# A change to a kernel

A Trainium2 kernel in Tile. Each change is traced through the code before it is run; then its result is given, and at the end why.

## The inputs

From the reference program:

~~~python
D_MODEL = 1024
BATCH = 1
SEQ = 2048
DEPTH = 1
DEC_BATCH = 1
DEC_SEQ = 64
PAST_LEN = 512
CHUNK = 64
LEFT_CHUNKS = 8
WINDOW_ROWS = LEFT_CHUNKS * CHUNK
BAND = (LEFT_CHUNKS + 1) * CHUNK
D_MIX = D_MODEL
W_A = D_MIX // 2
H_A = 8
DH_A = W_A // H_A
W_B = D_MIX - W_A
H_B = 4
DK_B = W_B // H_B
DV_B = W_B // H_B
REL_CLIP = 128
GLA_BLOCK = 16
EPS = 1e-6
ATTN_SCALE = DH_A ** -0.5
NEG_INF = -1e30
N_IN = 4 * W_A + 4 * W_B
SPLITS = [W_A, 2 * W_A, 3 * W_A, 4 * W_A, 4 * W_A + W_B, 4 * W_A + 2 * W_B, 4 * W_A + 3 * W_B]
kernel_name = 'hymba_chunkattn_hgrn2_stream_step'
_drawn_inputs = setup_inputs
def setup_inputs(seed: int = 0) -> dict:
    key = jax.random.key(seed)
    ks = jax.random.split(key, 12)
    f32 = jnp.float32
    R = min(WINDOW_ROWS, PAST_LEN)
    return {
        'x_prompt': jax.random.normal(ks[0], (BATCH, SEQ, D_MODEL), f32),
        'x_sample': jax.random.normal(ks[1], (DEC_BATCH, DEC_SEQ, D_MODEL), f32),
        'cache_attn_k': jax.random.normal(ks[2], (DEPTH, DEC_BATCH, R, H_A, DH_A), f32),
        'cache_attn_v': jax.random.normal(ks[3], (DEPTH, DEC_BATCH, R, H_A, DH_A), f32),
        'state_hgrn': 0.5 * jax.random.normal(ks[4], (DEPTH, DEC_BATCH, H_B, DK_B, DV_B), f32),
        'ln_in_g': 1.0 + 0.02 * jax.random.normal(ks[5], (DEPTH, D_MODEL), f32),
        'w_in': jax.random.normal(ks[6], (DEPTH, D_MODEL, N_IN), f32) * D_MODEL ** -0.5,
        'rel_bias': 0.1 * jax.random.normal(ks[7], (DEPTH, H_A, 2 * REL_CLIP + 1), f32),
        'lb_gamma': 0.1 * jax.random.normal(ks[8], (DEPTH + 1, W_B), f32),
        'hg_norm_g': 1.0 + 0.02 * jax.random.normal(ks[9], (DEPTH, H_B, DV_B), f32),
        'w_out': jax.random.normal(ks[10], (DEPTH, D_MIX, D_MODEL), f32) * D_MIX ** -0.5,
        'ln_f_g': 1.0 + 0.02 * jax.random.normal(ks[11], (D_MODEL,), f32),
    }
def setup_inputs(seed=0):
    import zlib
    import numpy as np
    out = dict(_drawn_inputs(seed))
    spreads = {}
    factors = {'cache_attn_k': 2.909, 'rel_bias': 8.0, 'hg_norm_g': 7.435, 'ln_f_g': 2.821}
    for name, (base, spread) in spreads.items():
        noise = np.random.default_rng([zlib.crc32(name.encode()), seed]).standard_normal(out[name].shape)
        drawn = base * np.exp(spread * noise) if base else spread * noise
        out[name] = __import__('jax').numpy.asarray(drawn.astype(out[name].dtype))
    for name, factor in factors.items():
        out[name] = (out[name] * factor).astype(out[name].dtype)
    return out
~~~

## The kernel

This version passes the check below. Parts that the changes do not touch are left out, as marked.

~~~python
from contextlib import ExitStack
import concourse.bass as bass
import concourse.tile as tile
from concourse import mybir
from concourse.masks import make_identity
from concourse._compat import with_exitstack
F32 = mybir.dt.float32
F32R = mybir.dt.float32r
U32 = mybir.dt.uint32
AF = mybir.ActivationFunctionType
ALU = mybir.AluOpType
ENG = mybir.EngineType
PSUM = bass.MemoryType.PSUM
DRAM = bass.MemoryType.DRAM
P = 128
D = 1024
KT = D // P
SEQ = 2048
DEC = 64
WIN = 512
NPAIR = 4
NHB = 4
EPS = 1e-6
WBUFS = 4
RAWB = 2
XNB = 3
PRB = 4
VTB = 3
BIG = 1e30
NEVER = 1e30
QUEUE = 800.0
SUPER = [
# ... lines 33 to 37 left out
NMAX = 576
JOBS = [[(k, g) for g in range(4) for k in ("hf", "hq", "hi", "hg", "pg", "pq", "pk", "pv")] for _ in SUPER]
JOBS[-1][-12:] = [("hf", 3), ("hq", 3), ("pv", 2), ("pq", 2), ("pk", 2), ("hi", 3), ("hg", 3), ("pg", 2), ("pv", 3),
                  ("pq", 3), ("pk", 3), ("pg", 3)]
class Plan:
    def __init__(self):
        self.now = 0.0
        self.free = {"A": 0.0, "D": 0.0, "P": 0.0, "S": 0.0}
        self.threads = []
        self.count = 0
        self.stuck = 0
    def spawn(self, gen, prio=1):
        self.count += 1
        th = [prio, self.count, gen, None]
        self.threads.append(th)
        self.threads.sort(key=lambda t: t[:2])
        return th
    def _ready(self, want):
        if want is None:
            return True
        if callable(want):
            return want()
        return self._when(want) <= self.now
    def _when(self, want):
        if isinstance(want, tuple):
            return max(want[1], self.free[want[0]] - QUEUE)
        if isinstance(want, Tok):
            return want.when()
        return want
# ... lines 67 to 84 left out
    def skip(self):
        times = [self._when(th[3]) for th in self.threads if th[3] is not None and not callable(th[3])]
        times = [t for t in times if t < NEVER]
        self.stuck = 0 if times else self.stuck + 1
        assert self.stuck < 1000, "no thread can go on"
        self.now = max(self.now, min(times)) if times else self.now + 100.0
    def main(self, gen):
        for want in gen:
            self.pump()
            while not self._ready(want):
                if not self.pump() and not self._ready(want):
                    if not callable(want):
                        times = [self._when(th[3]) for th in self.threads if th[3] is not None and not callable(th[3])]
                        self.now = min(times + [self._when(want)])
                    else:
                        self.skip()
    def drain(self):
        while self.threads:
            if not self.pump():
                self.skip()
    def mm(self, n, slow=False):
        self.now += 10.0 + 1.66 * n if slow else 12.0 + n / 2.37
    def pe(self):
        return self.now + 400.0
    def _on(self, e, ns, t):
        start = max(self.now, self.free[e], t)
        self.free[e] = start + ns
        return start + ns + 150.0
    def act(self, n, t=0.0):
        return self._on("A", 150.0 + 0.87 * n, t)
    def dve(self, n, t=0.0):
        return self._on("D", 150.0 + 1.05 * n, t)
    def pool(self, n, t=0.0):
        return self._on("P", 300.0 + 1.6 * n, t)
    def dma(self, kbytes, t=0.0):
        start = max(self.now, self.free["S"], t)
        self.free["S"] = start + kbytes * 2.8
        return self.free["S"] + 3500.0
class Tok:
    def __init__(self, plan, n):
        self.plan = plan
        self.at = [0.0] * n
    @property
    def n(self):
        return sum(t <= self.plan.now for t in self.at)
    def when(self):
        return min(self.at) if self.at else NEVER
    def take(self):
        self.at.remove(min(self.at))
    def get(self):
        while not self.n:
            yield self
        self.take()
    def put(self, k=1, t=0.0):
        self.at += [t] * k
@with_exitstack
def hymba_step(
# ... lines 142 to 147 left out
    state_in,
    ln_in_g,
    w_in,
    rel_rev,
# ... lines 152 to 163 left out
):
# ... lines 165 to 169 left out
    sp = nc.sync
    act.preload_act_table_set("natural_log_exp_and_others")
    ctx.enter_context(tc.manual_schedule(engines={ENG.PE, ENG.Activation, ENG.DVE, ENG.Pool, ENG.SP}))
    cst = ctx.enter_context(tc.tile_pool(name="cst", bufs=1))
    wk = ctx.enter_context(tc.tile_pool(name="wk", bufs=2))
    dr = ctx.enter_context(tc.tile_pool(name="dr", bufs=1, space=DRAM))
    ps = ctx.enter_context(tc.tile_pool(name="ps", bufs=2, space=PSUM))
    C = Plan()
    uid = [0]
    def T(pool_, shape, dt, tag, **kw):
        uid[0] += 1
        return pool_.tile(list(shape), dt, tag=tag, name=f"{tag}_{uid[0]}", **kw)
    def psum(tag, shape=(P, 512), bufs=1):
        return T(ps, shape, F32, tag, bufs=bufs)
    def acc_ps():
        return psum("acc", bufs=2)
    def s_ps():
        return psum("s", (P, 2, 512))
    def tr_ps():
        return psum("tr", bufs=2)
    def f32(ap):
        return ap.bitcast(F32)
    def f32r(ap):
        return ap.bitcast(F32R)
    def mm(out, w, x, n, slow=False, **kw):
        pe.matmul(out, w, x, **kw)
        C.mm(n, slow)
    def transpose(out, x, idn):
        pe.transpose(out, x, idn)
        C.now += 110.0
    tk = {k: Tok(C, n) for k, n in dict(acc=2, s_ps=1, tr=2, pv=1, g=1, pr=PRB, ph=2, sig=2, vT=VTB, mixa=2,
                                     w=WBUFS, raw=RAWB, xn=XNB, kv0=1, kv1=1, rec=1, sga=2, bias0=1, bias1=1, gf=1, gi=1, gg=1,
                                     ck=1, slot=4, x4=0, x5=0).items()}
    ident = T(cst, [P, P], F32, "ident")
    make_identity(nc, ident)
    ones = T(cst, [P, P], F32R, "ones")
    mask = T(cst, [P, P], U32, "mask")
    eps_t = T(cst, [P, 1], F32, "eps")
# ... lines 208 to 214 left out
    st_p = [None] * NHB
    have = set()
    def constants():
        pool.memset(eps_t, EPS)
        pool.memset(one_t, 1.0)
        maskf = asb[:, 0]
        pool.memset(maskf, 1.0)
        dve.tensor_copy(ones, maskf)
        pool.affine_select(out=maskf, in_=maskf, pattern=[[1, P]], compare_op=ALU.is_ge, fill=0.0,
                           base=0, channel_multiplier=-1)
        dve.tensor_copy(mask, maskf)
        pool.memset(reset, 1.0)
        pool.memset(reset.rearrange("p (b t) -> p b t", t=32)[:, :, 0:1], 0.0)
        pool.memset(asb, 0.0)
    def forget_bounds():
        lmx = T(cst, [P, NHB], F32, "lmx")
        le = T(cst, [P, 2, NHB], F32, "le")
        dve.tensor_tensor(lmx, lbg[:, 0], lbg[:, 1], ALU.max)
        for i in range(2):
            dve.tensor_sub(le[:, i], lbg[:, i], lmx)
        t = C.dve(300)
        yield lambda: "r1" in have
        act.activation(le, le, AF.Exp)
        t = C.act(8, t)
        yield lambda: "s1" in have
        dve.tensor_add(lmx, le[:, 0], le[:, 1])
        dve.reciprocal(lmx, lmx)
        dve.tensor_mul(lb, le[:, 0], lmx)
        dve.tensor_scalar(oml, lb, -1.0, 1.0, ALU.mult, ALU.add)
        C.dve(400, t)
        have.add("bounds")
    mixd = [T(dr, [8, P, b[1]], F32, f"mixd{i}") for i, b in enumerate(SUPER)]
    carry = [[T(dr, [P, 4, 512], F32, f"carry{s}_{p}") for p in range(NPAIR)] for s in range(len(SUPER) - 1)]
    biasd = [T(dr, [P, 2, 640], F32, f"biasd{p}") for p in range(NPAIR)]
    wd = [T(dr, [P, 2, KT, P], F32, f"wd{nt}") for nt in range(32)]
    wod = [T(dr, [P, 2, 4, 512], F32, f"wod{i}") for i in range(7)]
    pa = ctx.enter_context(tc.tile_pool(name="pa", bufs=1))
    px = ctx.enter_context(tc.tile_pool(name="px", bufs=1))
    stkG = ExitStack()
    pg = stkG.enter_context(tc.tile_pool(name="pg", bufs=1, side="right"))
    g_in = T(px, [P, D], F32, "gin")
    xh = T(px, [P, KT, NMAX], F32R, "xh")
    xl = T(px, [P, KT, NMAX], F32R, "xl")
    def w_pair():
        return T(px, [P, 2, KT, P], F32R, "w", bufs=WBUFS)
    def raw_tile():
        return T(px, [P, KT, P], F32, "wraw", bufs=RAWB)
    def rstd_of(ss, rows, n):
        r = T(wk, [P, 1], F32, "rstd", bufs=4)
        act.activation(r[:rows], ss[:rows], AF.Ln, bias=eps_t[:rows], scale=1.0 / n)
        act.activation(r[:rows], r[:rows], AF.Exp, scale=-0.5)
        return r
    def x_rows(sb, c, rows):
        if c < WIN:
            tok = SUPER[sb][0] + c
            return x_prompt[tok : tok + rows, :]
        return x_sample[:rows, :]
    x_there = {}
    x_left = {(-1, 0): True, (-1, 1): True}
    def x_tile(sb, half, c, here=None, gain=None):
        off, bn = SUPER[sb][3][half]
        rows = min(P, off + bn - c)
        if here is None:
            yield from tk["xn"].get()
            xn = T(px, [P, D], F32, "xn", bufs=XNB)
            sp.dma_start(xn[:rows], x_rows(sb, c, rows))
            t = C.dma(512)
        else:
            xn, t = here
        if half and not sb:
            yield lambda: x_there.get((0, 0, 0), (0, 0))[0] == 4
        yield "A", t
        yield from tk["ck"].get()
        junk = T(wk, [P, D], mybir.dt.bfloat16, "ck", bufs=1)
        ss = T(wk, [P, 1], F32, "ss", bufs=4)
        act.activation(junk[:rows], xn[:rows], AF.Square, accum_out=ss[:rows])
        r = rstd_of(ss, rows, D)
        tk["ck"].put()
        t = C.act(1700, t)
        have.add(f"r{c // P}")
        if not sb:
            yield lambda: "gain" in have and (not half or x_there.get((0, 0, 1), (0, 0))[0] == 4)
        g = g_in[:rows] if gain is None else gain
        cut = (slice(0, 512), slice(512, D)) if not sb else (slice(0, D),)
        ends = []
        for k0 in (0, 4):
            if k0 == 0 or not sb:
                c_ = cut[k0 // 4]
                yield "D", t
                dve.scalar_tensor_tensor(xn[:rows, c_], xn[:rows, c_], r[:rows], g[:, c_], ALU.mult, ALU.mult)
                t = C.dve(c_.stop - c_.start + 20, t)
                if k0:
                    have.add(f"s{c // P}")
            yield lambda: x_left.get((sb - 1, half), False)
            yield t
            tags = ("g", "tr") if sb else ("tr", "pv", "g")
            while not any(tk[x].n for x in tags):
                some = [tk[x].when() for x in tags]
                yield min(some) if min(some) < NEVER else C.now + 150.0
            tag = [x for x in tags if tk[x].n][0]
            tk[tag].take()
            pt = psum(tag, bufs={"g": 1, "pv": 1}.get(tag, 2))
            for kt in range(k0, k0 + 4):
                transpose(pt[:, (kt - k0) * P : (kt - k0) * P + rows], xn[:rows, kt * P : (kt + 1) * P],
                          ident[:rows, :rows])
            ends.append((k0, tag, pt, C.pe()))
            if k0 and here is None:
                tk["xn"].put(1, C.pe())
            C.spawn(x_split(sb, half, c, rows, *ends[-1]), 0 if sb or half else -1)
    def x_split(sb, half, c, rows, k0, tag, pt, t):
        yield "A", t
        src = pt.rearrange("p (j t) -> p j t", t=P)[:, :, :rows]
        dh = xh[:, k0 : k0 + 4, c : c + rows]
        dl = xl[:, k0 : k0 + 4, c : c + rows]
        act.copy(dh, src)
        t = C.act(512, t)
        there(sb, half, k0, 0, t)
        yield "D", t
        dve.tensor_sub(dl, src, f32(dh))
        t = C.dve(512, t)
        tk[tag].put(1, t)
        there(sb, half, k0, 1, t)
    def there(sb, half, k0, part, t):
        for key in ((sb, half, part), (sb, half, part, k0)):
            n, last = x_there.get(key, (0, 0.0))
            x_there[key] = (n + 1, max(last, t))
    def x_ready(sb, half, part, k0):
        tiles = (SUPER[sb][3][half][1] + P - 1) // P
        n, t = x_there.get((sb, half, part, k0), (0, 0.0))
        return n == tiles and t <= C.now
    order = []
    feature = dict(hf=20, hq=16, hi=24, hg=28, pg=12, pq=0, pk=4, pv=8)
    for sb, jobs in enumerate(JOBS):
        order += [(sb, feature[k] + g) for k, g in jobs]
    w_at = {}
    raws = {}
    def weights():
        for j, (sb, nt) in enumerate(order):
            if sb:
                yield lambda: j - 1 in w_at
                yield from tk["w"].get()
                w = w_pair()
                sp.dma_start(f32(w), wd[nt])
                t = C.dma(1024)
                w_at[j] = (w, t, t)
                continue
            if j in raws:
                raw, t, tok = raws.pop(j)
            else:
                yield from tk["raw"].get()
                raw = raw_tile()
                sp.dma_start(raw, w_in[nt].rearrange("p (k n) -> p k n", k=KT))
                t, tok = C.dma(512), "raw"
            C.spawn(w_split(j, nt, raw, t, tok), 2)
    def w_split(j, nt, raw, t, tok):
        yield "P", t
        yield lambda: j == 0 or j - 1 in w_at
        yield from tk["w"].get()
        w = w_pair()
        if j < 3:
            pool.tensor_copy(w[:, 0], raw)
            t = C.pool(700, t)
        else:
            dve.tensor_copy(w[:, 0], raw)
            t = C.dve(540, t)
        th = t
        yield "P", t
        for k in range(0, KT, 2):
            pool.tensor_sub(w[:, 1, k : k + 2], raw[:, k : k + 2], f32(w[:, 0, k : k + 2]))
            t = C.pool(320, t)
            if k == 0:
                w_at[j] = (w, th, t + 2500.0)
            if k < KT - 2:
                yield "P", t - 300.0
        if tok:
            tk[tok].put()
        yield t
        sp.dma_start(wd[nt], f32(w))
        C.dma(1024)
    def out_weights():
        for a in range(4):
            for tag in ("raw", "raw", "xn", "xn"):
                yield from tk[tag].get()
            r0, r1 = (raw_tile().rearrange("p k n -> p (k n)") for _ in range(2))
            stage = [T(px, [P, D], F32, "xn", bufs=XNB) for _ in range(2)]
            sp.dma_start(r0, w_out[a * P : (a + 1) * P, :])
            sp.dma_start(r1, w_out[(a + 4) * P : (a + 5) * P, :])
            yield "A", C.dma(1024)
            b11, b12, b21, b22 = r0[:, :512], r0[:, 512:], r1[:, :512], r1[:, 512:]
            state = dict(n=0, t=C.now)
            cols = [slice(c, c + 256) for c in (0, 256)]
            def split(i, src):
# ... lines 407 to 409 left out
                for c in cols:
                    yield "A", t
                    act.copy(f32r(st[:, c]), src[:, c])
                    t = C.act(256, t)
                    yield "P", t
# ... lines 415 to 419 left out
            def minus(out, x, y):
                for c in cols:
                    yield "P", state["t"]
                    pool.tensor_sub(out[:, c], x[:, c], y[:, c])
                    state["t"] = C.pool(320, state["t"])
# ... lines 425 to 436 left out
                yield from split(i, src)
            for tag, n in (("raw", 2), ("xn", 2)):
                tk[tag].put(n, C.now + 4000.0)
            yield C.now + 6000.0
    def project(j, ranges, evac, close=True, ready=None):
        yield lambda: j in w_at
        w, th, tl = w_at[j]
        yield th
        if ready:
            yield lambda: ready(0, 0)
        for off, bn in ranges:
            yield from tk["acc"].get()
            acc = acc_ps()
            n = 0
            for i, (wi, x) in enumerate(((0, xh), (0, xl), (1, xh))):
                if i == 2:
                    yield tl
                for kt in range(KT):
                    if ready and i < 2 and kt % 4 == 0:
                        yield lambda: ready(i, kt)
                    mm(acc[:, :bn], w[:, wi, kt, :], x[:, kt, off : off + bn], bn,
                       start=(kt == 0 and i == 0), stop=(kt == KT - 1 and i == 2))
                    n += 1
                    if n % 2 == 0:
                        yield None
            C.spawn(evac(acc[:, :bn], off, bn, C.pe()), 0)
        if close:
            tk["w"].put(1, C.pe())
    def silu_to(dst, tok=None):
        def ev(acc, off, bn, t):
            if tok:
                yield lambda: tok()
            yield from tk["sig"].get()
            yield "A", t
# ... lines 471 to 482 left out
    QW = 704
    ql = T(pa, [P, 2, QW], F32R, "ql")
    def split_k(src, kd, c0, n, t):
        c = slice(c0, c0 + n)
        for h in range(2):
            act.copy(kd[own[h], h, c], src[own[h]])
            t = C.act(n, t)
            yield "D", t
            dve.tensor_sub(kd[own[1 - h], h, c], src[own[h]], f32(kd[own[h], h, c]))
            t = C.dve(n, t)
            if h == 0:
                yield "A", t - 300.0
    def split_v(src, v, t0, nt, rows, t):
        s4 = src.rearrange("p t (h d) -> p t h d", h=2)
        dh = v[:rows, t0 : t0 + nt, 0::3, :]
        act.copy(dh, s4)
        t = C.act(nt * P, t)
        yield "D", t
        dve.tensor_sub(v[:rows, t0 : t0 + nt, 1:3, :], s4, f32(dh))
        return C.dve(nt * P, t)
    def rows_out(src, out, cols, t):
        rows = src.shape[0]
        sp.dma_start(out[:rows, cols].rearrange("p (a j) -> p a j", a=4), src.rearrange("p (a j) -> p a j", a=4))
        return C.dma(rows)
    def new_rows(src, off, bn, p, out_p, out_s, tok, t):
        full = bn // P
        segs = [(a, b, rows, out) for a, b, rows, out in ((0, full, P, out_p), (full, full + 1, bn - full * P, out_s))
                if rows and out is not None]
        if not segs:
            tok.put(1, t)
            return
# ... lines 514 to 516 left out
        for a, b, rows, out in segs:
# ... lines 518 to 521 left out
        for a, b, rows, out in segs:
            s3 = pt[:rows, a * P : b * P].rearrange("p (t d) -> p t d", d=P)
            yield from tk["sig"].get()
            yield "D", t
            st = T(wk, [P, 512], F32, "sig", bufs=2).rearrange("p (t d) -> p t d", d=P)
            dve.tensor_copy(st[:rows, : b - a], s3)
            t = C.dve((b - a) * P)
            yield t
# ... lines 530 to 537 left out
    def split_rows(src, v, h, t0, nt, rows, t):
        s = src.rearrange("p (h a t j) -> p h a t j", h=2, a=2, t=nt)[:, h]
        hi, lo = (v[:rows, h, t0 : t0 + nt, x, :].rearrange("p t (a j) -> p a t j", a=2) for x in (h, 1 - h))
        act.copy(hi, s)
        t = C.act(nt * 64 + 80, t)
        yield "D", t
        dve.tensor_sub(lo, s, f32(hi))
        return C.dve(nt * 64 + 30, t)
    def turn_blocks(dst, src, bn):
        full = bn // P * P
        if full:
            dve.transpose(dst[:, :full].rearrange("p (b t j) -> p t b j", b=4, j=32),
                          src[:, :full].rearrange("p (t b j) -> p t b j", b=4, j=32))
        if bn > full:
            dve.transpose(dst[:, full:bn], src[:, full:bn])
        return C.dve(bn + 60)
    def turn_rows(tile_, bn, t):
# ... lines 555 to 557 left out
        if bn > full:
            parts.append((full, bn - full, (bn - full) // 32))
        backs = []
        for c, n, nb in parts:
            uid[0] += 1
            room = dr.tile([nb * 32, 4, n // nb], F32, tag=f"way{uid[0]}", name=f"way{uid[0]}")
            to = room.rearrange("(b i) a x -> a i b x", b=nb)
            for a in range(4):
                sp.dma_start(to[a], tile_[32 * a : 32 * a + 32, c : c + n].rearrange("p (b x) -> p b x", b=nb))
            backs.append((tile_[: nb * 32, c : c + 4 * (n // nb)], room, C.dma(n / 2)))
        for d, room, t in backs:
            yield t
# ... lines 570 to 575 left out
    def turn_windows():
        sp.dma_start(wind, bass.AP(rel_rev.tensor, P - 1, [[383, 2 * NPAIR], [-1, P], [1, 256]]))
        C.dma(1024)
# ... lines 579 to 611 left out
        d.sb, d.p = sb, p
# ... lines 613 to 723 left out
        def all_in():
            if last and p == NPAIR - 1 and d.v_n[1] == d.k_n[1] == d.q_n[1] == n:
                have.add("projected")
        def got_all(k):
            all_in()
            if not last and (d.k_n if k else d.v_n)[1] == n:
                yield (d.k_t if k else d.v_t)[1] + 500.0
                cd = carry[sb][p]
                if k:
                    sp.dma_start(cd[:, 0:2, :], f32(d.kd[:, :, WIN : 2 * WIN]))
                else:
                    sp.dma_start(cd[:, 2:4, :], f32(d.v[:, :, 4:8]).rearrange("p h t s d -> p h (t s d)"))
                C.dma(512)
        d.sg_t = None
        d.sg_n = 0
        def sg():
            if d.sg is None:
                d.sg = T(pa, [P, NMAX], F32, "sga", bufs=2)
            return d.sg
        def sga_free():
            if d.sg is None and d.sg_t is None:
                if tk["sga"].n == 0:
                    return False
                tk["sga"].take()
                d.sg_t = True
            return True
# ... lines 750 to 754 left out
        def ev_g(acc, off, bn, t):
            yield from gate(acc, off, bn, t)
            d.sg_n += bn
# ... lines 758 to 787 left out
    def softmax_exp(s, nm, nk, out, t):
        sm = T(wk, [P, 1], F32, "sm", bufs=4)
        act.activation(s[:, :nk], s[:, :nk], AF.Exp, bias=nm[:, 0:1], scale=-1.0, accum_out=sm)
        t = C.act(nk + 300, t)
        yield "D", t
        dve.reciprocal(sm, sm)
        dve.tensor_scalar(s[:, :nk], s[:, :nk], sm, None, ALU.mult)
        t = C.dve(0.55 * nk + 150, t)
        out.append((s, t))
    def vcols(v, t, h, rows):
        return (v[:rows, h, t] if v is room["v"] else v[:rows, t, 2 * h : 2 * h + 2, :]).rearrange("p s d -> p (s d)")
    def split_p(pt, ph, krows, wid, t):
        act.copy(ph[:krows, 0, :wid], pt[:krows, :wid])
        t = C.act(wid, t)
        yield "D", t
        dve.tensor_sub(ph[:krows, 1, :wid], pt[:krows, :wid], f32(ph[:krows, 0, :wid]))
        return C.dve(wid, t)
# ... lines 805 to 830 left out
    def finish_pv(h, pv, mix, qn, t):
        hs, ls = own[h], own[1 - h]
        act.copy(mix[hs, :qn], pv[ls, 0, :qn])
        t = C.act(qn, t)
        yield "D", t
        for i in range(2):
            dve.tensor_add(mix[hs, :qn], mix[hs, :qn], pv[hs, i, :qn])
            t = C.dve(qn, t)
        return t
    def attend(d, g0, h, prs, mixes, before, mine):
# ... lines 841 to 844 left out
        yield max(prs[0][0][1], prs[1][0][1]) + 300.0
        def piece(kt, b):
            pr = prs[b][0][0]
            nk = min(5, b0 + b + 1) * P
            first = b0 + b + 1 - nk // P
            return (pr, (kt - first) * P, b * P)
# ... lines 851 to 901 left out
        sb, p = d.sb, d.p
# ... lines 903 to 927 left out
    def mix_out(d, mix, g0, n, t, last):
        yield lambda: d.sg_n >= g0 + n
        yield "P", t
        pool.tensor_mul(mix[:, :n], mix[:, :n], d.sg[:, g0 : g0 + n])
        t = C.pool(n + 50, t)
        if last:
            tk["sga"].put()
        yield t
        sp.dma_start(mixd[d.sb][d.p, :, g0 : g0 + n], mix[:, :n])
        tk["mixa"].put()
        done_a[d.sb] = done_a.get(d.sb, 0) + n
# ... lines 939 to 1049 left out
        r.sb, r.h = sb, h
# ... lines 1051 to 1053 left out
        def front():
            if r.front is None:
                if tk["gf"].n == 0:
                    return False
                tk["gf"].take()
                r.front = True
                r.qs = T(pg, [P, NMAX], F32, "gq")
                r.kk = T(pg, [P, NMAX], F32, "gk")
                r.bc = T(pg, [P, NMAX], F32, "gb")
            return True
# ... lines 1064 to 1107 left out
        def ifree():
            if r.gi is None:
                if tk["gi"].n == 0:
                    return False
                tk["gi"].take()
                r.gi = True
                r.iv = T(pg, [P, 5 * P], F32, "gi")
            return True
        def qd():
            return r.qs
        r.gg = None
        def gfree():
            if r.gg is None:
                if tk["gg"].n == 0:
                    return False
                tk["gg"].take()
                r.gg = True
                r.sg = T(pg, [P, NMAX], F32, "gg")
            return True
        def sgd():
            return r.sg
        def counted(ev, name):
            def run(acc, off, bn, t):
                yield from ev(acc, off, bn, t)
                setattr(r, name, getattr(r, name) + bn)
                r.t = max(r.t, C.now + 900.0)
            return run
        return r, dict(f=ev_f, q=counted(silu_to(qd, front), "q_n"), i=ev_i, g=counted(silu_to(sgd, gfree), "g_n"))
    def recurrence(r):
        sb, h = r.sb, r.h
        t0, n, blocks = SUPER[sb][:3]
        for bi, (off, bn) in enumerate(blocks):
            lastb = bi == len(blocks) - 1
            yield lambda: r.f_n >= off + bn and r.q_n >= off + bn
            yield r.t
            yield from tk["rec"].get()
            yield from rec_block(r, off, bn, lastb)
            tk["rec"].put()
        tk["gi"].put()
    def rec_block(r, off, bn, lastb):
        sb, h = r.sb, r.h
# ... lines 1149 to 1153 left out
        def tmp(tag, dt=F32):
            return T(pg, [P, 512], dt, tag)
        def v3(t):
            return t[:, :bn].rearrange("p (b t) -> p b t", t=32)
# ... lines 1158 to 1189 left out
        E = v3(eb)[:, :, 31]
# ... lines 1191 to 1218 left out
        A = asb
        def bank():
            return psum("g").rearrange("p (c t) -> p c t", t=P)
        def merged():
            if nprc:
                yield slice(0, nprc), P
            if bn % P:
                yield slice(nprc, nprc + 1), DEC
# ... lines 1227 to 1283 left out
        before = []
        S = None if t0 + off == 0 else st_p[h]
        outs = []
        for i, (cc, nbk, smp) in enumerate(chunks):
# ... lines 1288 to 1306 left out
            S = new
# ... lines 1308 to 1359 left out
    NPROD = 7
    ADDS = [[(0, 0)], [(0, 0)], [], [(0, 1), (1, 1)], [], [(0, 1)], [(1, 0)]]
# ... lines 1362 to 1372 left out
    def ready_rows(sb):
        n = SUPER[sb][1]
        return done_a.get(sb, 0) >= NPAIR * n and all(done_g.get((sb, h), 0) >= n for h in range(NHB))
    def residual():
        rooms = (("xn",), ("bias0", "bias1"), ("x4", "pr", "pr"), ("x5", "sga"))
        def free(tags):
            return (all(tk[t].n for t in tags) and (tags[0] == "xn" or "scores" in have)
                    and (tags[0] != "x4" or tk["pr"].n > 2))
# ... lines 1381 to 1392 left out
    def last_bias():
        return T(wk, [P, 2, 640], F32, "bias", bufs=1).rearrange("p a c -> p (a c)")[:, :D]
    def load_residual(res, src, rows):
        l, r, _, x = res
        if x is not None:
            sp.dma_start(x[:rows], src)
        else:
            sp.dma_start(l[:rows], src[:, :512])
            sp.dma_start(r[:rows], src[:, 512:])
        return C.dma(512 * rows / P)
    def out_load(i):
        sb, c = pairs[i]
# ... lines 1405 to 1470 left out
            (pool if e == "P" else dve).tensor_sub(m[1][:, c], src[:, c], f32(m[0][:, c]))
# ... lines 1472 to 1491 left out
    def sample_load():
        yield lambda: ready_rows(1) and ready_rows(len(SUPER) - 1)
        yield from tk["pr"].get()
        mr = T(wk, [P, 640], F32, "pr", bufs=PRB)[:, : 8 * DEC].rearrange("p (k t) -> p k t", t=DEC)
        sp.dma_start(mr, mixd[1][:, :, WIN : WIN + DEC].rearrange("f p t -> p f t"))
        rows_at["s"] = (mr, C.dma(256))
        r = yield from residual()
        tx = load_residual(r, x_rows(1, WIN, DEC), DEC)
        outp["s"] = dict(res=[r], t=[tx], left=[[2, 2]], b0={}, first=set(), rows=DEC, y=[y_sample])
# ... lines 1501 to 1515 left out
    def out_bank():
        tags = ("acc", "g", "tr", "pv")
        late = done_a.get(len(SUPER) - 1, 0) >= NPAIR * WIN
        while True:
            late = done_a.get(len(SUPER) - 1, 0) >= NPAIR * WIN
            some = tags if late else tags[:2]
            if any(tk[x].n for x in some):
                break
            yield min((tk[x] for x in some), key=Tok.when)
        tag = [x for x in some if tk[x].n][0]
        tk[tag].take()
        return tag, psum(tag, bufs={"g": 1, "pv": 1}.get(tag, 2))
# ... lines 1528 to 1537 left out
        for kt in range(4):
# ... lines 1539 to 1545 left out
    def out_add(o, tile_, half, part, t, e="D"):
# ... lines 1547 to 1559 left out
        if o["left"][tile_][half] == 0:
            C.spawn(out_norm(o, tile_, half, t), 0)
        return t
    def out_adds(i, k, bank, t):
        o = outp[i]
        u = reset if i % 2 else asb.rearrange("p c t -> p (c t)")
        if k == 0:
            yield lambda: i < 2 or outp[i - 2]["u"] == 4
            yield "A", t
            act.copy(u, bank[1])
            o["u"] = 1
            C.act(512, t)
        elif k in (2, 4):
            yield lambda: o["u"] == k // 2
            yield "D", t
# ... lines 1575 to 1579 left out
        for tile_, half in ADDS[k]:
# ... lines 1581 to 1587 left out
                t = yield from out_add(o, tile_, half, u, t, "P")
            o["u"] = 4
    def out_norm(o, tile_, half, t):
        rows = o["rows"]
        x = o["res"][tile_]
        end = o is outp.get(len(pairs) - 1)
        yield "A", t
        yield from tk["ck"].get()
# ... lines 1596 to 1599 left out
        tk["ck"].put()
        if tile_ not in o["first"]:
            o["first"].add(tile_)
            b0 = T(wk, [P, 1], F32, "b0", bufs=4)
            yield "D", t
            dve.tensor_scalar(b0[:rows], ss[:rows], 1.0 / D, EPS, ALU.mult, ALU.add)
            C.dve(10, t)
            o["b0"][tile_] = b0
# ... lines 1608 to 1613 left out
        y = o["y"][tile_]
        if x[3] is not None and not end:
            yield "D", t
            dve.scalar_tensor_tensor(x[3][:rows], x[3][:rows], r[:rows], g_in[:rows], ALU.mult, ALU.mult)
            t = C.dve(1070, t)
            yield t
            sp.dma_start(y, x[3][:rows])
            C.dma(512 * rows / P)
        else:
            for a in range(2):
                c = slice(a * 512, a * 512 + 512)
                yield "D", t
                dve.scalar_tensor_tensor(x[a][:rows], x[a][:rows], r[:rows], g_in[:rows, c], ALU.mult, ALU.mult)
                t = C.dve(530, t)
                yield t
                sp.dma_start(y[:, c], x[a][:rows])
                C.dma(256 * rows / P)
        for tag in x[2]:
            tk[tag].put(1, C.now + 4000.0)
    def out_sample():
        yield lambda: "s" in a_at and "s" in outp and len(wo) == NPROD
        m, t = a_at["s"]
        yield t
        o = outp["s"]
        for group, halves in (((0,), (0, 1)), ((1,), (0,)), ((3, 5), (1,))):
            bank = yield from out_bank()
            for n, k in enumerate(group):
                w = wo[k][0]
                for kt in range(4):
                    start, stop = n == 0 and kt == 0, n == len(group) - 1 and kt == 3
                    f = m[int(k in (1, 5))][:, kt]
                    for a in ((1, 0) if stop else (0, 1)):
                        if a:
                            mm(bank[1][:DEC], f[:, :DEC], w(1, kt), 512, start=False, stop=False)
                        else:
                            mm(bank[1][: 2 * DEC], f, w(0, kt), 512, start=start, stop=stop)
                    yield None
            C.spawn(sample_adds(bank, halves), 0)
        tk["slot"].put(1, C.pe())
    def sample_adds(bank, halves):
# ... lines 1654 to 1657 left out
        lo = T(wk, [P, 640], F32, "pr", bufs=PRB)
        act.copy(lo[:DEC, :512], bank[1][DEC : 2 * DEC])
        t = C.act(512, t)
        for half in halves:
            yield "D", t
            x = o["res"][0][half]
            dve.tensor_add(x[:DEC], x[:DEC], bank[1][:DEC])
            dve.tensor_add(x[:DEC], x[:DEC], lo[:DEC, :512])
            t = C.dve(1100, t)
            o["left"][0][half] -= 1
            if o["left"][0][half] == 0:
                C.spawn(out_norm(o, 0, half, t), 0)
        tk["pr"].put(1, t)
        tk[bank[0]].put(1, t)
    nsb = len(SUPER)
    def program():
        constants()
        kroom = f32(T(pa, [P, 2, WIN + NMAX], F32R, "kd")).rearrange("p a c -> p (a c)")
        vroom = f32(T(pa, [P, 2, 9, 2, 64], F32R, "v")).rearrange("p h t s d -> p (h t s d)")
        act.dma_start(g_in[0:1], ln_in_g.rearrange("(o d) -> o d", o=1))
        act.dma_start(lbg, lb_gamma)
        act.dma_start(g_norm, hg_norm_g)
        xr0 = [T(px, [P, D], F32, "xn", bufs=XNB) for _ in range(3)] + [kroom[:, :D]]
        wr0 = [raw_tile(), raw_tile(), kroom[:, D : 2 * D].rearrange("p (k n) -> p k n", k=KT),
               vroom[:, :D].rearrange("p (k n) -> p k n", k=KT)]
        for tag, n in (("raw", 2), ("xn", 3), ("kv0", 1), ("kv1", 1)):
            for _ in range(n):
                tk[tag].take()
        landed = {}
        C.now = 900.0
        for what, i in (("x", 0), ("x", 1), ("w", 0), ("x", 2), ("w", 1), ("x", 3), ("w", 2), ("w", 3)):
            if what == "x":
                sp.dma_start(xr0[i], x_rows(0, i * P, P))
            else:
                sp.dma_start(wr0[i], w_in[order[i][1]].rearrange("p (k n) -> p k n", k=KT))
            landed[what, i] = C.dma(640) - 1800.0
        turn_windows()
        for i in range(4):
            raws[i] = (wr0[i], landed["w", i], "raw" if i < 2 else None)
        spin = psum("g")
        gps = s_ps()
        tk["g"].take()
        tk["s_ps"].take()
        C.now = 1400.0
        C._on("P", 4000.0, 0.0)
        def first_x():
            for c in range(4):
                C.spawn(x_tile(0, c // 2, c * P, (xr0[c], landed["x", c]),
                               gps.rearrange("p a c -> p (a c)")), 0)
            yield lambda: x_there.get((0, 1, 1), (0, 0))[0] == 4
            tk["xn"].put(3, C.now)
            yield "A", C.now
            act.copy(g_in, gps.rearrange("p a c -> p (a c)"))
            tk["s_ps"].put(1, C.act(1024))
            for a in (f32(ql[64:128, 0]), f32(ql[0:64, 1])):
                yield "P", 0.0
                pool.memset(a, 0.0)
                C.pool(300)
            yield lambda: 3 in w_at
            tk["kv0"].put()
            tk["kv1"].put()
        def spinning():
            pe.matmul(spin[:, :P], ident, ident, start=True, stop=True)
        C.spawn(first_x(), 0)
        C.spawn(forget_bounds(), 1)
        C.spawn(weights(), 2)
        for _ in range(4):
            spinning()
            C.now += 400.0
            yield None
        for a in range(2):
            pe.matmul(gps[:, a], f32(ones)[0:1], g_in[0:1, a * 512 : a * 512 + 512], start=True, stop=True)
            C.now += 1000.0
            yield None
        have.add("gain")
        for _ in range(3):
            spinning()
            C.now += 330.0
            yield None
        tk["g"].put()
        j = 0
        for sb in range(nsb):
            last = sb == nsb - 1
            halves = SUPER[sb][3]
            blocks = SUPER[sb][2]
            if sb == 2:
                C.spawn(out_weights(), 3)
            made = {}
            for u, (kind, g) in enumerate(JOBS[sb]):
                if u == len(JOBS[sb]) - 8:
                    if last:
                        C.spawn(out_load(0), 1.5)
                        C.spawn(out_load(1), 1.6)
                        for rows in (out_rows_w(), out_rows_g(), out_rows_x(), out_rows_a()):
                            C.spawn(rows, 2)
                    else:
                        for half in range(2):
                            off, bn = SUPER[sb + 1][3][half]
                            for c in range(off, off + bn, P):
                                C.spawn(x_tile(sb + 1, half, c), 0.5 + 0.1 * half)
                if (kind[0], g) not in made:
                    d, evs = made[kind[0], g] = (head_jobs if kind[0] == "h" else pair_jobs)(sb, g)
                    C.spawn((recurrence if kind[0] == "h" else attention)(d), 1)
                evac = made[kind[0], g][1][kind[1]]
                if u in (1, len(JOBS[sb]) - 1):
                    for half in range(2):
                        yield from project(j - 1, [halves[half]], before, half == 1,
# ... lines 1765 to 1767 left out
                        if u > 1:
                            x_left[sb, half] = True
                elif u not in (0, len(JOBS[sb]) - 2):
                    yield from project(j, blocks, evac)
                before = evac
# ... lines 1773 to 1775 left out
    def wo_load(k, w):
        for part in range(2):
            hi = w(part, None)
            for r, c in hi:
                sp.dma_start(f32(r), wod[k][:, part, c])
        wo[k] = (lambda part, kt: w(part, kt), C.dma(2048))
    def flat4(hi, lo):
        def w(part, kt):
            x = (hi, lo)[part]
            if kt is None:
                return [(x.rearrange("p (k n) -> p k n", k=4), slice(0, 4))]
            return x[:, kt * 512 : kt * 512 + 512]
        return w
    def out_rows_g():
        yield lambda: done_g.get((len(SUPER) - 1, 3), 0) >= WIN
        yield C.now + 5000.0
        stkG.close()
        pw = ctx.enter_context(tc.tile_pool(name="pw", bufs=1, side="right"))
        turns = [0]
        def slot():
            turns[0] += 1
            if turns[0] % 5 == 0:
                c = slice(8 * 512, 9 * 512)
                return [x.rearrange("p k n -> p (k n)")[:, c].rearrange("p (k t) -> p k t", t=P) for x in (xh, xl)]
            m = T(pw, [P, 2, 4, P], F32R, "slot", bufs=4)
            return m[:, 0], m[:, 1]
        more.append(lambda: T(pw, [P, 512], F32, "rest"))
        tk["x5"].put()
        C.spawn(out_parts(slot), 1)
        wo_load(0, flat4(*(T(pw, [P, 4 * 512], F32R, f"b11{x}") for x in "hl")))
    def out_rows_w():
        yield lambda: len(order) - 1 in w_at
        for k in (1, 2):
            ws = []
            for _ in range(2):
                yield from tk["w"].get()
                ws.append(w_pair().rearrange("p a k n -> p (a k n)"))
            wo_load(k, flat4(*ws))
    def out_rows_x():
        yield lambda: (len(SUPER) - 1, 1) in x_left
        sp.dma_start(g_in, ln_f_g.rearrange("(o d) -> o d", o=1).broadcast_to([P, D]))
        hi = xh.rearrange("p k n -> p (k n)")
        lo = xl.rearrange("p k n -> p (k n)")
        tk["slot"].put()
        yield lambda: 1 in rows_at
        for k in (3, 4):
            c = slice((k - 3) * 2048, (k - 2) * 2048)
            wo_load(k, flat4(hi[:, c], lo[:, c]))
    def halves_of(hs, ls):
        def w(part, kt):
            x = (hs, ls)[part]
            if kt is None:
                return [(x[i], slice(2 * i, 2 * i + 2)) for i in range(2)]
            return x[kt // 2][:, kt % 2]
        return w
    def out_rows_a():
        yield lambda: "scores" in have
        hi = T(pa, [P, 2, WIN + NMAX], F32R, "kd").rearrange("p a c -> p (a c)")[:, : 4 * 512]
        q = T(pa, [P, 2, QW], F32R, "q")
# ... lines 1835 to 1841 left out
        for _ in range(2):
# ... lines 1843 to 1847 left out
_INS = ['x_prompt', 'x_sample', 'cache_attn_k', 'cache_attn_v', 'state_hgrn', 'ln_in_g', 'w_in',
        'rel_bias', 'lb_gamma', 'hg_norm_g', 'w_out', 'ln_f_g']
_OUTS = [((2048, 1024), 'float32'), ((64, 1024), 'float32'), ((512, 512), 'float32'), ((512, 512), 'float32'),
         ((4, 128, 128), 'float32'), ((64, 512), 'float32'), ((64, 512), 'float32'), ((4, 128, 128), 'float32')]
_SHAPES = [(1, 2048, 1024), (1, 64, 1024), (1, 1, 512, 8, 64), (1, 1, 512, 8, 64), (1, 1, 4, 128, 128),
# ... lines 1853 to 1876 left out
def kernel(**inputs):
# ... lines 1878 to 1884 left out
    for name in _INS:
        a = _np.ascontiguousarray(_layout(name, _np.asarray(inputs[name])))
        arrays[f"in_{name}_dram"] = a
        args.append(nc.dram_tensor(f"in_{name}_dram", a.shape, _mybir.dt.from_np(a.dtype), kind="ExternalInput").ap())
    for i, (shape, dtype) in enumerate(_OUTS):
        dt = _mybir.dt.from_np(_np.dtype(dtype))
        args.append(nc.dram_tensor(f"out_{i}_dram", shape, dt, kind="ExternalOutput").ap())
# ... lines 1892 to 1896 left out
~~~

## The check

Each version is built for the chip and then run in the instruction-level simulator with its race detector on. The run must end, and the outputs must be finite and agree with the reference within bounds. A version can fail by a data race, a semaphore race, a deadlock, NaN or inf, wrong values, a read of memory that it has not written, or a refusal by the build. The simulator fills memory that was never written with NaN and refuses most reads of bytes that still belong to an earlier tile. Tile gives a tile its slot at its first write; tiles of one tag take their slots in the order in which the code first writes them, while other ready work may be reordered; a deadlock over slots is found when the kernel is built.

## Change 1, to the kernel above

~~~diff
--- before.py
+++ after.py
@@ -236,7 +236,7 @@
         yield lambda: "r1" in have
         act.activation(le, le, AF.Exp)
         t = C.act(8, t)
-        yield lambda: "s1" in have
+        yield lambda: "s3" in have
         dve.tensor_add(lmx, le[:, 0], le[:, 1])
         dve.reciprocal(lmx, lmx)
         dve.tensor_mul(lb, le[:, 0], lmx)
@@ -271,7 +271,7 @@
         return x_sample[:rows, :]
     x_there = {}
     x_left = {(-1, 0): True, (-1, 1): True}
-    def x_tile(sb, half, c, here=None, gain=None):
+    def x_tile(sb, half, c, here=None):
         off, bn = SUPER[sb][3][half]
         rows = min(P, off + bn - c)
         if here is None:
@@ -293,8 +293,8 @@
         t = C.act(1700, t)
         have.add(f"r{c // P}")
         if not sb:
-            yield lambda: "gain" in have and (not half or x_there.get((0, 0, 1), (0, 0))[0] == 4)
-        g = g_in[:rows] if gain is None else gain
+            yield lambda: not half or x_there.get((0, 0, 1), (0, 0))[0] == 4
+        g = g_in[:rows]
         cut = (slice(0, 512), slice(512, D)) if not sb else (slice(0, D),)
         ends = []
         for k0 in (0, 4):
@@ -329,6 +329,8 @@
         act.copy(dh, src)
         t = C.act(512, t)
         there(sb, half, k0, 0, t)
+        if not sb:
+            yield lambda: f"s{2 * half + 1}" in have
         yield "D", t
         dve.tensor_sub(dl, src, f32(dh))
         t = C.dve(512, t)
@@ -371,7 +373,7 @@
         yield lambda: j == 0 or j - 1 in w_at
         yield from tk["w"].get()
         w = w_pair()
-        if j < 3:
+        if j < 4:
             pool.tensor_copy(w[:, 0], raw)
             t = C.pool(700, t)
         else:
@@ -1674,7 +1676,6 @@
         constants()
         kroom = f32(T(pa, [P, 2, WIN + NMAX], F32R, "kd")).rearrange("p a c -> p (a c)")
         vroom = f32(T(pa, [P, 2, 9, 2, 64], F32R, "v")).rearrange("p h t s d -> p (h t s d)")
-        act.dma_start(g_in[0:1], ln_in_g.rearrange("(o d) -> o d", o=1))
         act.dma_start(lbg, lb_gamma)
         act.dma_start(g_norm, hg_norm_g)
         xr0 = [T(px, [P, D], F32, "xn", bufs=XNB) for _ in range(3)] + [kroom[:, :D]]
@@ -1685,9 +1686,11 @@
                 tk[tag].take()
         landed = {}
         C.now = 900.0
-        for what, i in (("x", 0), ("x", 1), ("w", 0), ("x", 2), ("w", 1), ("x", 3), ("w", 2), ("w", 3)):
+        for what, i in (("x", 0), ("g", 0), ("x", 1), ("w", 0), ("x", 2), ("w", 1), ("x", 3), ("w", 2), ("w", 3)):
             if what == "x":
                 sp.dma_start(xr0[i], x_rows(0, i * P, P))
+            elif what == "g":
+                sp.dma_start(g_in, ln_in_g.rearrange("(o d) -> o d", o=1).broadcast_to([P, D]))
             else:
                 sp.dma_start(wr0[i], w_in[order[i][1]].rearrange("p (k n) -> p k n", k=KT))
             landed[what, i] = C.dma(640) - 1800.0
@@ -1695,20 +1698,14 @@
         for i in range(4):
             raws[i] = (wr0[i], landed["w", i], "raw" if i < 2 else None)
         spin = psum("g")
-        gps = s_ps()
         tk["g"].take()
-        tk["s_ps"].take()
         C.now = 1400.0
         C._on("P", 4000.0, 0.0)
         def first_x():
             for c in range(4):
-                C.spawn(x_tile(0, c // 2, c * P, (xr0[c], landed["x", c]),
-                               gps.rearrange("p a c -> p (a c)")), 0)
+                C.spawn(x_tile(0, c // 2, c * P, (xr0[c], landed["x", c])), 0)
             yield lambda: x_there.get((0, 1, 1), (0, 0))[0] == 4
             tk["xn"].put(3, C.now)
-            yield "A", C.now
-            act.copy(g_in, gps.rearrange("p a c -> p (a c)"))
-            tk["s_ps"].put(1, C.act(1024))
             for a in (f32(ql[64:128, 0]), f32(ql[0:64, 1])):
                 yield "P", 0.0
                 pool.memset(a, 0.0)
@@ -1721,18 +1718,9 @@
         C.spawn(first_x(), 0)
         C.spawn(forget_bounds(), 1)
         C.spawn(weights(), 2)
-        for _ in range(4):
+        for _ in range(12):
             spinning()
-            C.now += 400.0
-            yield None
-        for a in range(2):
-            pe.matmul(gps[:, a], f32(ones)[0:1], g_in[0:1, a * 512 : a * 512 + 512], start=True, stop=True)
-            C.now += 1000.0
-            yield None
-        have.add("gain")
-        for _ in range(3):
-            spinning()
-            C.now += 330.0
+            C.now += 440.0
             yield None
         tk["g"].put()
         j = 0
~~~

### Trace

**Step 1. The hunks.**
- `forget_bounds`: the DVE tail (`lmx`, `lb`, `oml`) waits for "s3" instead of "s1".
- `x_tile`: the `gain` argument and the "gain" wait go; `g = g_in[:rows]` always.
- `x_split`: for sb 0, the DVE subtract into `xl`, and the return of the PSUM bank, wait for `s{2*half+1}`.
- `w_split`: for j = 3 the high part is copied by Pool instead of DVE.
- `program`: the one-row load of `g_in` on the Activation queue goes; an SP DMA fills all of `g_in` [128, 1024] by broadcast.
- `program`: `gps` (tag "s", two banks), its token take and put, the `act.copy` into `g_in`, the two `ones` matmuls and `have.add("gain")` go.
- `program`: 12 spin matmuls into `spin` (tag "g") replace 4 + 3.

**Step 2. Who raises "s3", and can `forget_bounds` starve?** `have.add(f"s{c // P}")` runs in `x_tile` when `k0` is 4 and sb is 0. `first_x` spawns c = 0, 128, 256, 384 with half 0, 0, 1, 1, so s0 to s3 are all raised. Tiles 2 and 3 wait for `x_there[(0,0,0)]` to count 4 (Activation copies of half 0), then for `(0,0,1)` to count 4 (DVE subtracts of half 0). Neither names "bounds". An evacuation of a `hf` job may hold an `acc` bank until "bounds"; its body is left out. Even with both `acc` banks held, `x_tile` draws only from "tr", "pv" and "g", so s3 comes without `acc`. The chain s1, half 0 subtracts, s3, bounds has no edge back.

**Step 3. Does the new wait in `x_split` exhaust the banks?** The take is `tags = ... ("tr", "pv", "g")`, with tokens tr 2, pv 1, and g held by the spin. Half 0, worst order: tile 0 k0=0 takes the first tr, tile 0 k0=4 the second, tile 1 k0=0 takes pv. All three splits park before `dve.tensor_sub(dl, ...)`. Tile 1 then reaches k0=4: the loop first issues `dve.scalar_tensor_tensor` and only then asks for a bank. "s1" is raised by that `have.add` ahead of the `while not any(...)` loop. The three splits go on, put their banks back, and tile 1 takes its fourth. Three banks suffice with none to spare.

If tile 1 runs ahead of tile 0, s1 comes sooner. Could tile 2 or 3 take a bank meanwhile? The kept wait `not half or x_there.get((0, 0, 1), (0, 0))[0] == 4` stops them before any take, and `there(..., 1, t)` follows `tk[tag].put`.

**Step 4. Half 1, same count.** At its start all half 0 splits have issued their subtracts, and their puts carry finite times. Need before s3: two banks for tile 2, one for tile 3. Who else might hold tr or pv then? The main thread is in the first projections (`u in (1, ...)`), half by half; its printed evacuation `silu_to` takes "sig". `recurrence` waits for `r.f_n >= off + bn`, which needs the forget evacuations and so the bounds; the pair jobs start at u = 4, after both halves were projected. `ev_f` is partly left out and is not guessed at. "g" is also returned once the 12 spins end, and main does not wait on s3 there. The fit holds.

**Step 5. Is the closure right?** `half` in `f"s{2 * half + 1}"` is a parameter of `x_split`: 1 gives s3, 0 gives s1. For sb > 0 the wait is skipped, where `if k0` under `k0 == 0 or not sb` would never raise the name. That branch cannot hang.

**Step 6. Engine order.** Each subtract reads `src` in PSUM and `dh` in SBUF: one PSUM tensor input, legal on the Vector engine. It is issued after its transposes and `act.copy`. A delayed subtract stands behind tile 1's scale, which needs x, r and gain only; r comes from Activation and needs no subtract of its half. The next transpose into a reused bank is issued after the subtract, because the token is put after it. Issue order across the queues therefore has no cycle, and Tile places the cross-engine waits.

**Step 7. `g_in`: is every byte written before the first read?** The loop now has `("g", 0)`, and `sp.dma_start(g_in, ... .broadcast_to([P, D]))` writes 128 x 1024 floats. `C.spawn(first_x(), 0)` comes later, so the write precedes every reader in traced order and Tile puts a wait on its completion. The Trainium skill's DMA page permits a repeated source; the destination names each element once. DMA completion is not FIFO, but the scale depends on this transfer's own semaphore. `landed["g", 0]` is an unused key. The Plan's estimate no longer covers the gain's arrival, which costs time alone. Both SBUF inputs of the scale, `xn` and `g_in`, start at partition 0, so the quadrant hang described in the skill's VectorE page does not arise.

The later writer of `g_in`, `out_rows_x`, waits for the last `x_left`, after the x tiles. No `act.copy` remains that could overwrite it. The values equal those the ones-matmul spread over the partitions.

**Step 8. The removed `gps`.** Does a printed line still need it or "gain"? `first_x` passes four arguments and the other caller `x_tile(sb + 1, half, c)` passes three. The `s_ps` token starts at 1 and is neither taken nor put here, so it stays 1; a stray put would have allowed two holders. The bank pair is first written by attention. `ones` is still written by `dve.tensor_copy(ones, maskf)`.

**Step 9. Spins.** All 12 write `spin[:, :P]` with `start=True, stop=True`, f32 ident on both sides, on one queue. `tk["g"]` is held throughout, so no other "g" tile gets its first write between them; the put follows the last. `spin` is never read, and its slot is released after the last matmul.

**Step 10. Pool copy for j = 3.** `pool.tensor_copy(w[:, 0], raw)` reads `vroom` in SBUF and writes an F32R tile in SBUF; no PSUM, so legal, as for j 0 to 2. The following Pool subtract reads what Pool just wrote, same partitions per core, and Tile orders it.

Can "v" be rewritten while Pool still has subtracts of j = 3 to issue? "kv1" is put once `3 in w_at`, set after the k=0 subtract; k = 2, 4, 6 follow at about 320 ns each. The first pair job is u = 4, after `project` of j = 3, which yields `tl = t + 2500`. The remaining three subtracts are planned within about 960 ns, so they are issued first. The Pool copy moves t by 160 ns, and `th`, `tl` move with it.

**Step 11. Small pools.** "rstd" and "ss" have 4 slots for 4 early tiles, each `r` last used at its tile's k0=4 scale. `lmx` and `le` sit in `cst` and simply live longer. No new space is taken.

**Step 12. Weighing.** No fault was found. The riskiest change is the held PSUM banks in `x_split`: three parked splits against three free banks, closed by `have.add(f"s{c // P}")` standing ahead of the fourth bank request. The riskiest new access is the read of `g_in`, closed by the full broadcast DMA traced before `first_x`. Unseen lines of `ev_f` and `pump` leave a small doubt. The forecast is a pass.

Verdict before the run: it passes the check (chance of passing: 90 in 100).

### Result

The version read memory that it had not written, or went out of bounds.

~~~text
RuntimeError: Attempt to read data for sbuf tensor w_101_263 (id: 40) accessed memory that's uninitialized
~~~

## Trying a fix

The message names a tile of tag `w` that is read where nothing was written. `project` reads the low part after `yield tl`, but `w_at[j]` is published after the `k == 0` subtract with the guess `t + 2500.0`; nothing says that k = 2, 4, 6 were issued. Step 10 counts 320 ns each, yet `pool(320)` is 300 + 1.6 * 320 = 812, plus 150. Undisturbed, k = 6 is issued about 1624 after `t`. A later weight's copy, `pool(700)` = 1420, can enter once `j - 1 in w_at` holds. `if j < 4` adds one such copy on Pool, behind which an earlier weight's subtracts wait; likely j = 1, since the main thread reads it early. Pool then writes after the matmul in program order. The repair must make the reader wait for the last subtract's issue. At `project` this covers every weight split in the first super-block, whatever Pool's load.

~~~diff
--- before.py
+++ after.py
@@ -389,4 +389,5 @@
             if k < KT - 2:
                 yield "P", t - 300.0
+        have.add(f"low{j}")
         if tok:
             tk[tok].put()
@@ -454,4 +455,5 @@
                 if i == 2:
                     yield tl
+                    yield lambda: j >= len(JOBS[0]) or f"low{j}" in have
                 for kt in range(KT):
                     if ready and i < 2 and kt % 4 == 0:
~~~

No low-part matmul can now be traced before its four subtracts. The subtract loop waits only for Pool's planned time, so the wait cannot close a cycle; later super-blocks load both parts in one DMA and skip it. It also holds u = 4 until the j = 3 subtracts are issued. The remaining risk is a shifted plan exposing another guess in left-out lines, or the later bounds. That risk is moderate. Chance of passing: 85 in 100.

The patched version passed the check.

The pass confirms that low-part matmuls were traced ahead of their subtracts; that the job was j = 1 stays only likely, as the body of `pump` is left out. No run tried the hunks one by one, so that the fourth Pool copy, and not another retimed line, used up the margin is likewise inferred. The patch cures the fault (the patched version was not run on a chip) and keeps all of the change. It gives up tracing the first low-part matmuls between the subtracts. The put of "kv1" still waits only for `3 in w_at`, but with the patch `project` of j = 3 cannot end before its subtracts are issued, and the first pair job is made after that.

## Why change 1 failed

The deciding rule comes from the code: a planned time in `Plan` does not ensure that another thread has issued its instruction. Tile can make a reader wait only for a writer issued before it, so a condition or the order of the code must put each producer's issue first. Before the change only the margin of the plan protected these matmuls. A chip would multiply by whatever bytes the tile's memory held, so it is harmed too (not run).

The trace in hindsight. Step 10 went wrong. It wrote "k = 2, 4, 6 follow at about 320 ns each" and "within about 960 ns". The argument of `C.pool` is the `n` of its cost formula, not a time: the three subtracts occupy Pool for 2436 ns. "The Pool copy moves t by 160 ns" is false too: 1420 + 150 against 717 + 150 is 703 ns, and the copy now occupies Pool.

The step applied these numbers only to the release of "kv1". It took `tl` as a guard and never asked whether the matmul reading `w[:, 1, kt, :]` must follow the Pool subtract writing it. Publication at `if k == 0`, the bare `yield tl` and the backlog term `self.free[want[0]] - QUEUE` in `_when` showed that nothing ensured it.

The same lines stand in the kernel that passed. Step 12 ranked PSUM banks and `g_in` first and missed the fragile guard. The trace named no fault.

To carry over. When a change moves work onto an engine or retimes a schedule planned in estimated nanoseconds, find each consumer gated only by a time and check that its producer must already have been issued. Work out the cost formula with the backlog included.
